# A change to a kernel

A Trainium2 kernel in raw Bass. Each change is traced through the code before it is run; then its result is given, and at the end why.

## The inputs

From the reference program:

~~~python
D_MODEL = 1024
BATCH = 1
SEQ = 512
DEPTH = 2
GROUP_WIDTH = D_MODEL // 4
N_GROUP_HEADS = 4
HEAD_DIM = GROUP_WIDTH // N_GROUP_HEADS
SC_KERNEL = 3
CF_KERNEL = 31
FFN_KERNEL = 3
MOBA_BLOCK = 256
MOBA_TOPK = 3
QUERY_BLOCK = 128
ROPE_THETA = 500000.0
ROPE_DIM = HEAD_DIM // 4
MLA_Q_RANK = 3 * GROUP_WIDTH // 2
MLA_KV_RANK = GROUP_WIDTH // 2
MLA_NOPE_DIM = HEAD_DIM
MLA_ROPE_DIM = HEAD_DIM // 2
MLA_V_DIM = HEAD_DIM
D_FF = ((8 * D_MODEL // 3 + 127) // 128) * 128
EPS = 1e-6
NEG = -1e30
SC_COLS = 3 * GROUP_WIDTH
CF_COLS = 2 * GROUP_WIDTH
MOBA_COLS = 3 * GROUP_WIDTH
MLA_COLS = MLA_Q_RANK + MLA_KV_RANK + MLA_ROPE_DIM
IN_COLS = SC_COLS + CF_COLS + MOBA_COLS + MLA_COLS
SPLITS = (SC_COLS, SC_COLS + CF_COLS, SC_COLS + CF_COLS + MOBA_COLS)
MIX_WIDTH = 4 * GROUP_WIDTH
kernel_name = "hybrid_parallel_conv_moba_mla_block"
_drawn_inputs = setup_inputs
def setup_inputs(seed: int = 0) -> dict:
    key = jax.random.key(seed)
    ks = jax.random.split(key, 20)
    f32 = jnp.float32
    def nrm(k, shape, scale):
        return jax.random.normal(k, shape, f32) * scale
    def gain(k, shape):
        return 1.0 + 0.02 * jax.random.normal(k, shape, f32)
    L = DEPTH
    return {
        "x": jax.random.normal(ks[0], (BATCH, SEQ, D_MODEL), f32),
        "norm_mix_pre": gain(ks[1], (L, D_MODEL)),
        "norm_mix_post": gain(ks[2], (L, D_MODEL)),
        "norm_ffn_pre": gain(ks[3], (L, D_MODEL)),
        "norm_ffn_post": gain(ks[4], (L, D_MODEL)),
        "w_in": nrm(ks[5], (L, D_MODEL, IN_COLS), D_MODEL ** -0.5),
        "conv_a": nrm(ks[6], (L, SC_KERNEL, GROUP_WIDTH), SC_KERNEL ** -0.5),
        "conv_b": nrm(ks[7], (L, CF_KERNEL, GROUP_WIDTH), CF_KERNEL ** -0.5),
        "conv_b_bias": nrm(ks[8], (L, GROUP_WIDTH), 0.01),
        "ln_b_gain": gain(ks[9], (L, GROUP_WIDTH)),
        "ln_b_bias": nrm(ks[10], (L, GROUP_WIDTH), 0.01),
        "mla_q_norm": gain(ks[11], (L, MLA_Q_RANK)),
        "mla_kv_norm": gain(ks[12], (L, MLA_KV_RANK)),
        "w_uq": nrm(ks[13], (L, MLA_Q_RANK, N_GROUP_HEADS * (MLA_NOPE_DIM + MLA_ROPE_DIM)), MLA_Q_RANK ** -0.5),
        "w_ukv": nrm(ks[14], (L, MLA_KV_RANK, N_GROUP_HEADS * (MLA_NOPE_DIM + MLA_V_DIM)), MLA_KV_RANK ** -0.5),
        "w_out": nrm(ks[15], (L, MIX_WIDTH, D_MODEL), MIX_WIDTH ** -0.5),
        "w_ffn_up": nrm(ks[16], (L, D_MODEL, 2 * D_FF), D_MODEL ** -0.5),
        "conv_ffn": nrm(ks[17], (L, FFN_KERNEL, 2 * D_FF), FFN_KERNEL ** -0.5),
        "w_ffn_down": nrm(ks[18], (L, D_FF, D_MODEL), D_FF ** -0.5),
    }
def setup_inputs(seed=0):
    import zlib
    import numpy as np
    out = dict(_drawn_inputs(seed))
    spreads = {}
    factors = {'norm_ffn_post': 3.274,
     'conv_b_bias': 4.33,
     'ln_b_gain': 10.462,
     'ln_b_bias': 35.045,
     'mla_q_norm': 8.0,
     'mla_kv_norm': 8.0}
    for name, (base, spread) in spreads.items():
        noise = np.random.default_rng([zlib.crc32(name.encode()), seed]).standard_normal(out[name].shape)
        drawn = base * np.exp(spread * noise) if base else spread * noise
        out[name] = __import__('jax').numpy.asarray(drawn.astype(out[name].dtype))
    for name, factor in factors.items():
        out[name] = (out[name] * factor).astype(out[name].dtype)
    return out
~~~

## The kernel

This version passes the check below. Parts that the changes do not touch are left out, as marked.

~~~python
import concourse.bass as bass
from concourse import mybir
from contextlib import ExitStack
P = 128
T = 512
TC = T // P
D = 1024
KD = D // P
HALF = D // 2
DEPTH = 2
GW = 256
HEADS = 4
DH = 64
MLA_ROPE = 32
MLA_QK = DH + MLA_ROPE
Q_RANK, KV_RANK = 384, 128
D_FF = 2816
NF = D_FF // P
EPS = 1e-6
MASKED = -1e30
MOBA_SCALE = DH ** -0.5
MLA_SCALE = MLA_QK ** -0.5
CF_TAPS, SC_TAPS, FFN_TAPS = 31, 3, 3
SC0 = 0
CF0 = 3 * GW
MB0 = CF0 + 2 * GW
ML0 = MB0 + 3 * GW
KR0 = ML0 + Q_RANK + KV_RANK
SMALL = []
# ... lines 30 to 34 left out
NSMALL = _at
VC = {n: a for n, a, _ in SMALL}
VC["conv_ffn"] = NSMALL
NVEC = NSMALL + FFN_TAPS * 2 * NF
HALFROWS = NVEC // 2
W_IN_COLS = ([CF0 + GW, CF0, CF0 + GW + P, CF0 + P]
             + [MB0, MB0 + GW, MB0 + P, MB0 + GW + P]
             + [None, None]
             + [ML0 + Q_RANK, KR0 - DH]
             + [ML0, ML0 + P, ML0 + 2 * P]
             + [SC0 + 2 * GW, SC0, SC0 + GW, SC0 + 2 * GW + P, SC0 + P, SC0 + GW + P])
U_VAL = 8
U_KR = 11
U_UKV, U_UR, U_UQ = 21, 22, 23
U_OUT = 24
U_UP = U_OUT + 2 * KD
U_DOWN = U_UP + 2 * NF
NU = U_DOWN + 2 * NF
RAW, SPLIT = 3, 4
LEAD = 3
assert NU % SPLIT == 0
G_CF, G_QK, G_V, G_CKV, G_KR, G_CQ, G_SC = 0, 4, 8, 10, 11, 12, 15
G_MK, G_MV, G_MR, G_MQ, G_PV = 21, 23, 25, 26, 28
G_UP = 36
NG = G_UP + 2 * NF
STAT, SCORE0, PT_BANKS = 4, 5, (2, 3)
RING = (0, 1, 2, 3, 5, 6)
CF_BANK = 7
LATENT_BANKS = (5, 3, 6, 7, 0, 1, 2)
PV_BANKS = (0, 1, 7)
UP_BANKS = (4, 5, 6, 7)
MIX, FFN = 0, 1
def bank_of(g):
    if g < G_MK:
        return RING[g % len(RING)]
    if g < G_PV:
        return LATENT_BANKS[g - G_MK]
    if g < G_UP:
        return PV_BANKS[(g - G_PV) % 3]
    return UP_BANKS[(g - G_UP) % 4]
def bank_user(g):
    if bank_of(g) == CF_BANK:
        return None
    return max(u for u in range(g) if bank_of(u) == bank_of(g))
def y_bank(stage, c):
    return (4 + 2 * c) % 8 if stage == MIX else 2 * c
EVENTS = ["ckv", "cq", "ln"]
SQUARES = dict(ckv=1, cq=3, ln=2)
WIDTH = dict(ckv=KV_RANK, cq=Q_RANK, ln=GW)
NEV = len(EVENTS)
NSQ = sum(SQUARES.values())
NADD = NSQ - NEV
def squares_before(ev):
    return sum(SQUARES[e] for e in EVENTS[:EVENTS.index(ev)])
def adds_before(ev):
    return sum(SQUARES[e] - 1 for e in EVENTS[:EVENTS.index(ev)])
RMS_ORDER = [("y", 0), ("y", 1), ("x", 0), ("x", 1), ("y", 2), ("y", 3), ("x", 2), ("x", 3)]
def rms_no(l, stage, what, c):
    if l < 0:
        return c
    if (l, stage) == (DEPTH - 1, FFN):
        return TC + l * 16 + 8 + c
    return TC + l * 16 + stage * 8 + RMS_ORDER.index((what, c))
CF_VECTOR = {3: 2, 4: 1, 5: 1, 6: 1, 7: 1, 8: 4, 9: 4, 10: 4, 11: 2, 12: 4, 13: 4, 14: 3}
CF_SCALAR = {3: 1, **{g: 3 for g in range(4, 14)}}
assert sum(CF_VECTOR.values()) == CF_TAPS and sum(CF_SCALAR.values()) == CF_TAPS
N_ATT = 2 * HEADS * TC
NPROB = 3
TRAIL = 3
VALUES_AFTER = (3, 5, 6)
ATT_TAIL = TRAIL + 5
def hybrid_trunk_kernel(nc, inp, rope_tables, out):
# ... lines 107 to 109 left out
    ALU = mybir.AluOpType
    ACT = mybir.ActivationFunctionType
    def fp(ap):
        return ap.bitcast(f32)
    with ExitStack() as ctx:
        def sem(name):
            return ctx.enter_context(nc.semaphore(name))
        at = [-(-nc.sbuf_base // 32) * 32]
        def place(name, shape, dt, offset=None, width=4):
            size = width
            for n in shape[1:]:
                size *= n
            if offset is None:
                offset = at[0]
                at[0] += -(-size // 32) * 32
            return nc.alloc_sbuf_tensor_at(name, shape, dt, offset=offset)
        x = place("x", [P, TC, D], f32)
        xn = place("xn", [P, KD, 2, T], f32r)
        slots_at = at[0]
        hid = place("hid", [P, NF, 2, T], f32r)
        SLOT = 2 * T * 4
        raw = place("raw", [P, RAW, 8 * P], f32)
        wsp = place("wsp", [P, SPLIT, 2, 8 * P], f32r)
        ident = place("ident", [P, P], f32)
# ... lines 134 to 162 left out
        Y_SLOT = dict(a=0, b=2, c=4, d=6)
        QM, KM, VM, VL, CQN, CKVN, PT = 8, 10, 12, 14, 16, 19, 16
        def slot(n):
            return slots_at + n * SLOT
        vm = hid[:, VM:VM + 2, :, :].rearrange("p a b t -> p (a b t)").rearrange("p (s c d) -> p s c d", s=2, c=TC)
# ... lines 168 to 172 left out
        def pt_of(h, c, s):
            tile = pt_early if c < 2 else pt_late
            return tile[:, h % 2, s, 0:c + 1, (c % 2) * P:(c % 2 + 1) * P]
        cf_u = place("cf_u", [P, 2, T + CF_TAPS - 1], f32, slot(VL))
        sc_w = place("sc_w", [P, T], f32, slot(VL) + 5120)
        rot = place("rot", [P, 2, T], f32, slot(Y_SLOT["d"]))
        shuf = place("shuf", [P, T], f32, slot(Y_SLOT["d"] + 1))
        cf_th = place("cf_th", [P, 2, T], f32, slot(Y_SLOT["c"]))
        kr = place("kr", [P, 2, T], f32r, slot(Y_SLOT["c"] + 1))
        ml_rot = place("ml_rot", [P, T], f32, slot(Y_SLOT["d"]))
        ml_shuf = place("ml_shuf", [P, T], f32, slot(Y_SLOT["d"]) + 4 * T)
        ln_sq = place("ln_sq", [P, 2, T], f32, slot(Y_SLOT["d"] + 1))
        ml_rope = place("ml_rope", [P, 2, T], f32r, slot(Y_SLOT["d"] + 1))
        cf_tmp = place("cf_tmp", [P, 2, T], f32, slot(CQN + 2))
# ... lines 187 to 191 left out
        ps = ctx.enter_context(nc.psum_tensor("ps", [P, 8, T], f32))
        EV_BANK = dict(ckv=STAT, cq=STAT, ln=CF_BANK)
        EV_SQ = dict(ckv=sq, cq=sq, ln=ln_sq)
        EV_VAR = dict(ckv=var, cq=var, ln=ln_var)
        EV_RSTD = dict(ckv=rstd, cq=rstd, ln=ln_rstd)
# ... lines 197 to 202 left out
        hi_done = sem("hi_done")
# ... lines 204 to 215 left out
        group_done = sem("group_done")
# ... lines 217 to 246 left out
        vm_hi = sem("vm_hi")
        vm_ready = sem("vm_ready")
        vl_hi = sem("vl_hi")
        vl_ready = sem("vl_ready")
        lat_in = sem("lat_in")
        lat_norm = sem("lat_norm")
        lat_hi = sem("lat_hi")
        lat_ready = sem("lat_ready")
        kr_taken = sem("kr_taken")
        kr_done = sem("kr_done")
        kr_hi = sem("kr_hi")
        kr_lo = sem("kr_lo")
        kr_placed = sem("kr_placed")
        keys_moved = sem("keys_moved")
        queries_moved = sem("queries_moved")
# ... lines 262 to 280 left out
        tanh_done = sem("tanh_done")
        f_done = sem("f_done")
        f_hi = sem("f_hi")
        f_ready = sem("f_ready")
        stored = sem("stored")
        def weight_source(l, u):
            if u in (U_VAL, U_VAL + 1):
                r0 = (u - U_VAL) * 4 * P
                v = inp["w_in"][l, r0:r0 + 4 * P, MB0 + 2 * GW:MB0 + 3 * GW]
                return v.rearrange("(k p) n -> p k n", p=P), 4, 2 * P
            if u < U_UKV:
                n = P if u != U_KR else MLA_QK
                v = inp["w_in"][l, :, W_IN_COLS[u]:W_IN_COLS[u] + n]
                return v.rearrange("(k p) n -> p k n", p=P), KD, n
            if u == U_UKV:
                return inp["w_ukv"][l, :, :].rearrange("(k p) n -> p k n", p=P), 1, 2 * GW
            if u < U_OUT:
                c0, n = (GW, P) if u == U_UR else (0, GW)
                return inp["w_uq"][l, :, c0:c0 + n].rearrange("(k p) n -> p k n", p=P), 3, n
            if u < U_UP:
                k = (u - U_OUT) % KD
                return inp["w_out"][l, k * P:(k + 1) * P, :].rearrange("(k p) n -> p k n", p=P), 1, D
            if u < U_DOWN:
                j = u - U_UP
                c0 = (j % 2) * D_FF + (j // 2) * P
                return inp["w_ffn_up"][l, :, c0:c0 + P].rearrange("(k p) n -> p k n", p=P), KD, P
            k = (u - U_DOWN) % NF
            return inp["w_ffn_down"][l, k * P:(k + 1) * P, :].rearrange("(k p) n -> p k n", p=P), 1, D
        def unit_shape(u):
            if u in (U_VAL, U_VAL + 1):
                return 4, 2 * P
            if u == U_KR:
                return KD, MLA_QK
            if u == U_UKV:
                return 1, 2 * GW
            if u in (U_UR, U_UQ):
                return 3, P if u == U_UR else GW
            return (KD, P) if u < U_OUT or U_UP <= u < U_DOWN else (1, D)
        ROWS = 2 * (KD - 1) + 2 * (NF - 1)
        def released(l, u):
            if u < U_UKV:
                return group_done, l * NG + (u + 1 if u != U_VAL else u + 2)
            if u < U_OUT:
                return group_done, l * NG + (G_MR, G_MQ, G_PV)[u - U_UKV]
            if u < U_UP:
                half, k = divmod(u - U_OUT, KD)
                if k == KD - 1:
                    return y_done, l * 2 * TC + 2 * half + 2
                return row_done, l * ROWS + half * (KD - 1) + k + 1
            if u < U_DOWN:
                return group_done, l * NG + G_UP + u - U_UP + 1
            half, k = divmod(u - U_DOWN, NF)
            if k == NF - 1:
                return y_done, l * 2 * TC + TC + 2 * half + 2
            return row_done, l * ROWS + 2 * (KD - 1) + half * (NF - 1) + k + 1
        def weights(u):
            nk, n = unit_shape(u)
            return wsp[:, u % SPLIT, :, 0:nk * n].rearrange("p s (k n) -> p s k n", n=n)
        def split_hi(act, l, u):
            l, u = l + u // NU, u % NU
            if l == DEPTH:
                return
            nk, n = unit_shape(u)
            r, turn = (l * NU + u) % RAW, (l * NU + u) // RAW
            act.wait_ge(raw_in[r], 16 * (turn + 1))
            if l * NU + u >= SPLIT:
                s, count = released(*divmod(l * NU + u - SPLIT, NU))
                act.wait_ge(s, count)
            act.activation(wsp[:, u % SPLIT, 0, 0:nk * n], raw[:, r, 0:nk * n], ACT.Copy).then_inc(hi_done, 1)
        def split_lo(eng, l, u):
            l, u = l + u // NU, u % NU
            if l == DEPTH:
                return
            nk, n = unit_shape(u)
            eng.wait_ge(hi_done, l * NU + u + 1)
            eng.tensor_tensor(wsp[:, u % SPLIT, 1, 0:nk * n], raw[:, (l * NU + u) % RAW, 0:nk * n],
                              fp(wsp[:, u % SPLIT, 0, 0:nk * n]), ALU.subtract).then_inc(lo_done, 1)
        def col(l, name, c=0):
            a = VC[name] + c
            return vec_all[:, l, a:a + 1]
        def xn_at(c, q, s):
            return xn[:, 4 * q:4 * q + 4, s, c * P:(c + 1) * P]
        def xt_at(stage, c, q):
            return ps[:, y_bank(stage, c) + q, :].rearrange("p (k t) -> p k t", t=P)
        def norm_no(l, stage):
            return 2 * l + stage + 1
        block = ctx.enter_context(nc.Block())
        @block.sync
        def _(sp):
            x_v = inp["x"][0, :, :].rearrange("(c p) f -> p c f", p=P)
            def load_x(c):
                sp.dma_start(x[:, c, :], x_v[:, c, :]).then_inc(x_in[c], 16)
            def load(l, u):
                if l * NU + u >= RAW:
                    sp.wait_ge(lo_done, l * NU + u - RAW + 1)
                src, nk, n = weight_source(l, u)
                r = (l * NU + u) % RAW
                dst = raw[:, r, 0:nk * n].rearrange("p (k n) -> p k n", n=n)
                sp.dma_start(dst, src).then_inc(raw_in[r], 16)
            def load_gain(stage, i, name, l):
                sp.dma_start(gains[stage][:, i, :], inp[name][l, :].partition_broadcast(P)).then_inc(gain_in, 16)
            def place_heads(l):
                sp.wait_ge(group_done, l * NG + G_MK)
                sp.wait_ge(kr_lo, l + 1)
                for h in (1, 3):
                    sp.dma_start(fp(ml_k[h][DH:MLA_QK, :, :]), fp(kr[DH:MLA_QK, :, :])).then_inc(kr_placed, 16)
                sp.wait_ge(kn_ready, l * 2 + 2)
                for h in (1, 3):
                    sp.dma_start(fp(ml_k[h][0:DH, :, :]), fp(ml_k[h - 1][DH:P, :, :])).then_inc(keys_moved, 16)
                sp.wait_ge(qn_ready, l * 2 + 2)
                for h in (1, 3):
                    sp.dma_start(fp(ml_q[h][0:DH, :, :]), fp(ml_q[h - 1][DH:P, :, :])).then_inc(queries_moved, 16)
                sp.wait_ge(keys_moved, (l + 1) * 32)
                for h in (0, 2):
                    sp.dma_start(fp(ml_k[h][DH:MLA_QK, :, :]), fp(kr[DH:MLA_QK, :, :])).then_inc(kr_placed, 16)
                sp.wait_ge(rope_ready, l + 1)
                sp.wait_ge(queries_moved, (l + 1) * 32)
# ... lines 398 to 431 left out
        def _(pe):
            def product(dst, a, b, start, stop):
                pe.matmul(dst, a[0], b[0], start=start, stop=False, skip_group_check=True)
                pe.matmul(dst, a[0], b[1], start=False, stop=False, skip_group_check=True)
                return pe.matmul(dst, a[1], b[0], start=False, stop=stop, skip_group_check=True)
            def pair(tile, rows_=slice(0, P)):
                return tile[rows_, 0, :], tile[rows_, 1, :]
            def weights_ready(l, u):
                pe.wait_ge(lo_done, l * NU + u + 1)
            def dense(u, bank, rhs, m=P, c0=0, cols=slice(0, T), ks=None):
                w = weights(u)
                nk = len(rhs)
                for k in ks or range(nk):
                    last = product(ps[0:m, bank, cols], (w[:, 0, k, c0:c0 + m], w[:, 1, k, c0:c0 + m]), rhs[k],
                                   k == 0, k == nk - 1)
                return last
            x_pairs = [pair(xn[:, k]) for k in range(KD)]
            def bank_free(l, g):
                if g < G_QK:
                    s, count = (cf_tanh if g % 2 == 0 else glu_done), l * 2 + g // 2 + 1
                elif g < G_V:
                    s, count = qk_taken, l * 4 + g - G_QK + 1
                elif g < G_CKV:
                    s, count = vm_ready, l * 2 + g - G_V + 1
                elif g == G_CKV:
                    s, count = lat_in, l * 4 + 1
                elif g == G_KR:
                    s, count = kr_taken, l + 1
                elif g < G_SC:
                    s, count = lat_in, l * 4 + g - G_CQ + 2
                elif g < G_MK:
                    c, kind = divmod(g - G_SC, 3)
                    s, count = (sc_gate, sc_prod, sc_val)[kind], l * 2 + c + 1
                elif g < G_MV:
                    s, count = kn_ready, l * 2 + g - G_MK + 1
                elif g < G_MR:
                    s, count = vl_ready, l * 2 + g - G_MV + 1
                elif g == G_MR:
                    s, count = q_taken, l + 1
                elif g < G_PV:
                    s, count = qn_ready, l * 2 + g - G_MQ + 1
                elif g < G_UP:
                    s, count = pv_ready, l * 2 * HEADS + g - G_PV + 1
                else:
                    s, count = taps_done, l * 2 * NF + g - G_UP + 1
                pe.wait_ge(s, count)
            def bank_taken_over(l, g):
                user = bank_user(g)
                if user is not None:
                    bank_free(l, user)
            def transposes_x(n, stage, c):
                pe.wait_ge(xs_done, n * TC + c + 1)
                for q in range(2):
                    for i in range(4):
                        k = 4 * q + i
                        last = pe.transpose(xt_at(stage, c, q)[:, i, :], xs[:, c % 2, k * P:(k + 1) * P], ident[:, :])
                    last.then_inc(xt_done, 1)
            def first_groups(l, n, stage, u0, g0):
                for half in range(2):
                    cols = slice(half * 2 * P, (half + 1) * 2 * P)
                    pe.wait_ge(xl_done, n * 2 * TC + 4 * half + 4)
                    for j in range(4):
                        weights_ready(l, u0 + j)
                        last = dense(u0 + j, bank_of(g0 + j), [(a[:, cols], b[:, cols]) for a, b in x_pairs], cols=cols)
                        if half:
                            last.then_inc(group_done, 1)
                        elif j >= 2:
                            if n == 0:
                                pe.wait_ge(vec_set, DEPTH)
                            transposes_x(n, stage, j)
            def row_product(l, u, k, nk, stage, half):
                weights_ready(l, u)
                w = weights(u)
# ... lines 505 to 514 left out
            def stat(ev, l):
                n = SQUARES[ev]
                if n > 1:
                    pe.wait_ge(add_done, l * NADD + adds_before(ev) + n - 1)
                else:
                    pe.wait_ge(sq_done, l * NSQ + squares_before(ev) + n)
                if ev == "cq":
                    pe.wait_ge(lat_norm, l * 4 + 1)
                elif ev == "ln":
                    pe.wait_ge(cf_cent, l * 2 + 2)
                for c in range(TC):
                    last = pe.matmul(ps[:, EV_BANK[ev], c:c + 1], EV_SQ[ev][:, 0, c * P:(c + 1) * P], ones[:, 0:1],
                                     start=True, stop=True)
                last.then_inc(stat_done, 1)
            def spread(ev, l):
                pe.wait_ge(rstd_done, l * NEV + EVENTS.index(ev) + 1)
                for c in range(TC):
                    last = pe.matmul(ps[:, EV_BANK[ev], c * P:(c + 1) * P], EV_RSTD[ev][:, c:c + 1].to_broadcast([P, P]),
                                     ident[:, :], start=True, stop=True)
                last.then_inc(spread_done, 1)
# ... lines 535 to 540 left out
                last.then_inc(vt_done, 1)
            transposes_x(0, FFN, 0)
            transposes_x(0, FFN, 1)
            for l in range(DEPTH):
                first_groups(l, 2 * l, FFN, 0, 0)
                for g in range(4, G_MK):
                    if g >= len(RING):
                        bank_taken_over(l, g)
                    if g in (G_V, G_V + 1):
                        weights_ready(l, U_VAL + 1)
                        for h in range(2):
                            c = 2 * (g - G_V) + h
                            for k in range(KD):
                                w = weights(U_VAL + k // 4)
                                xk = [xn[:, k, s, c * P:(c + 1) * P] for s in range(2)]
                                last = product(ps[:, bank_of(g), h * GW:(h + 1) * GW], xk,
                                               (w[:, 0, k % 4, :], w[:, 1, k % 4, :]), k == 0, k == KD - 1)
                    else:
                        weights_ready(l, g)
                        if g == 18:
                            dense(g, bank_of(g), x_pairs, ks=range(KD // 2))
                            stat("ln", l)
                            last = dense(g, bank_of(g), x_pairs, ks=range(KD // 2, KD))
                        else:
                            last = dense(g, bank_of(g), x_pairs, m=MLA_QK if g == G_KR else P)
                    last.then_inc(group_done, 1)
                    if g == 13:
                        stat("ckv", l)
                    if g == 16:
                        spread("ckv", l)
                        pe.wait_ge(cf_conv, l + 1)
                        pe.wait_ge(cf_sum, (l + 1) * (CF_TAPS - 1))
                        for c in range(2):
# ... lines 574 to 582 left out
                for i in range(2):
                    g = G_MK + i
                    bank_taken_over(l, g)
                    dense(U_UKV, bank_of(g), [pair(hid[:, CKVN])], c0=i * P).then_inc(group_done, 1)
                wkv = weights(U_UKV)
                for half in range(2):
# ... lines 589 to 592 left out
                    for j in range(2):
                        c = 2 * half + j
                        last = product(ps[:, bank_of(g), j * GW:(j + 1) * GW],
                                       [hid[:, CKVN, s, c * P:(c + 1) * P] for s in range(2)],
                                       [wkv[:, s, 0, GW:2 * GW] for s in range(2)], True, True)
                    last.then_inc(group_done, 1)
                pe.wait_ge(lat_ready, l * 4 + 4)
                latents = [pair(hid[:, CQN + j]) for j in range(3)]
# ... lines 601 to 630 left out
                def transposes(t):
                    c = t % TC
                    pe.wait_ge(prob_done, l * N_ATT + t + 1)
                    if t >= 2:
                        pe.wait_ge(pt_ready, l * N_ATT + t - 1)
                    else:
                        bank_free(l, (G_MQ + 1, G_MK + 1)[t])
                    for kc in range(c + 1):
                        last = pe.transpose(ps[:, PT_BANKS[t % 2], kc * P:(kc + 1) * P],
                                            prob[:, t % NPROB, kc * P:(kc + 1) * P], ident[:, :])
                    last.then_inc(pt_done, 1)
# ... lines 642 to 659 left out
                def keep_clock():
                    pe.matmul(ps[:, STAT, :], hid[:, QM, 0, 0:P], hid[:, KM, 0, :], start=True, stop=True,
                              skip_group_check=True)
# ... lines 663 to 712 left out
            def sums(ev, l):
                for k in range(1, SQUARES[ev]):
                    pool.wait_ge(sq_done, l * NSQ + squares_before(ev) + k + 1)
                    if k > 1:
                        pool.wait_ge(add_done, l * NADD + adds_before(ev) + k - 1)
                    tile = EV_SQ[ev]
                    pool.tensor_tensor(tile[:, 0, :], tile[:, 0, :], tile[:, 1, :], ALU.add).then_inc(add_done, 1)
            def rsqrt(ev, l):
                pool.wait_ge(var_done, l * NEV + EVENTS.index(ev) + 1)
                pool.tensor_tensor(EV_RSTD[ev][:, :], EV_VAR[ev][:, :], power[:, :], ALU.pow).then_inc(rstd_done, 1)
            def token_rsqrt(n):
                i = n % 16
                pool.wait_ge(rms_var, n + 1)
                pool.tensor_tensor(rms_r[:, i:i + 1], rms_v[:, i:i + 1], power[:, 0:1], ALU.pow).then_inc(rms_rstd, 1)
# ... lines 727 to 763 left out
        def _(dve):
            class Steps:
                n = 0
                def mark(self, ins):
                    ins.then_inc(v_step, 1)
                    self.n += 1
                def wait(self):
                    dve.wait_ge(v_step, self.n)
            st = Steps()
            def own(s, count):
                dve.wait_ge(s, count)
            def group_ready(g, l):
                dve.wait_ge(group_done, l * NG + g + 1)
            def token_var(n):
                i = n % 16
                dve.wait_ge(ssq_done, n + 1)
                dve.tensor_scalar(rms_v[:, i:i + 1], ssq[:, i:i + 1], 1.0 / D, EPS, ALU.mult, ALU.add)\
                   .then_inc(rms_var, 1)
            def token_scale(n):
                dve.wait_ge(rms_rstd, n + 1)
                return rms_r[:, n % 16:n % 16 + 1]
            def update(l, stage, c):
                n = l * 2 * TC + stage * TC + c
                r = token_scale(rms_no(l, stage, "y", c))
                b = y_bank(stage, c)
                if n:
                    own(x_done, n)
                dve.scalar_tensor_tensor(yt[:, :, :], ps[:, b:b + 2, :], r,
                                         gains[stage][:, 0, :].rearrange("p (b f) -> p b f", f=HALF),
                                         ALU.mult, ALU.mult).then_inc(yt_done, 1)
                own(yt_done, n + 1)
                dve.tensor_tensor(x[:, c, :], x[:, c, :], yt[:, :, :].rearrange("p b f -> p (b f)"), ALU.add)\
                   .then_inc(x_done, 1)
            def normed(l, stage, c):
                n = norm_no(l, stage)
                r = token_scale(rms_no(l, stage, "x", c))
                if n * TC + c >= 2:
                    dve.wait_ge(xt_done, (n * TC + c - 2) * 2 + 2)
                dve.scalar_tensor_tensor(xs[:, c % 2, :], x[:, c, :], r, gains[stage][:, 1, :], ALU.mult, ALU.mult)\
                   .then_inc(xs_done, 1)
            def normed_lo(l, stage, c):
                n = norm_no(l, stage)
                for q in range(2):
                    dve.wait_ge(xh_done, (n * TC + c) * 2 + q + 1)
                    dve.tensor_tensor(xn_at(c, q, 1), xt_at(stage, c, q), fp(xn_at(c, q, 0)), ALU.subtract)\
                       .then_inc(xl_done, 1)
            def vectors(l):
                dve.wait_ge(vt_done, l + 1)
                st.mark(dve.tensor_copy(vec_all[:, l, :], ps[:, 5 + l, 0:NVEC]))
                st.wait()
                a = VC["conv_b"]
                dve.tensor_scalar(vec_all[:, l, a:a + 2 * CF_TAPS], ps[:, 5 + l, a:a + 2 * CF_TAPS], 0.5, None,
                                  ALU.mult).then_inc(vec_set, 1)
            def start(c):
                return rms_no(-1, FFN, "x", c)
# ... lines 819 to 837 left out
            def event_var(ev, l):
                dve.wait_ge(stat_done, l * NEV + EVENTS.index(ev) + 1)
                dve.tensor_scalar(EV_VAR[ev][:, :], ps[:, EV_BANK[ev], 0:TC], 1.0 / WIDTH[ev], EPS, ALU.mult, ALU.add)\
                   .then_inc(var_done, 1)
            def scale_ready(ev, l):
                dve.wait_ge(spread_done, l * NEV + EVENTS.index(ev) + 1)
            for l in range(DEPTH):
                own(vec_set, l + 1)
                dve.memset(cf_u[:, :, 0:CF_TAPS - 1], 0.0)
                st.mark(dve.memset(sc_u[:, 0:SC_TAPS - 1], 0.0))
                def rotate(e, shuf_, table, half, rows_, g, taken, count):
                    mask = [(j + half) % (2 * half) if j < 2 * half else j for j in range(32)]
                    src = ps[rows_, bank_of(g), :]
                    dve.tensor_tensor(e, src, table[rows_, 0, :], ALU.mult)
                    dve.stream_shuffle(shuf_, src, mask).then_inc(taken, 1)
                    own(taken, count)
                    st.mark(dve.tensor_tensor(shuf_, shuf_, table[rows_, 1, :], ALU.mult))
                    st.wait()
                    return dve.tensor_tensor(e, e, shuf_, ALU.add)
                def rot_lo(n):
                    dve.wait_ge(rot_hi, l * 5 + n + 1)
                    dst, e = hid[:, (QM, KM, QM + 1, KM + 1)[n]], rot[:, n % 2, :]
                    dve.tensor_tensor(dst[:, 1, :], e, fp(dst[:, 0, :]), ALU.subtract).then_inc(qk_ready, 1)
                def group_a_lo(c):
                    dve.wait_ge(y_hi, l * 4 + 3 * c + 1)
                    dst = hid[:, Y_SLOT["a"] + c]
                    dve.tensor_tensor(dst[:, 1, :], sc_w[:, :], fp(dst[:, 0, :]), ALU.subtract).then_inc(y_ready, 1)
                cf_j = 0
                for g in range(G_MK):
                    if g >= 1:
                        split_lo(dve, l, g + LEAD)
                    if g == G_V + 1:
                        rot_lo(3)
                    if G_V < g <= G_V + 2:
                        i = g - 1 - G_V
                        dve.wait_ge(vm_hi, l * 2 + i + 1)
                        dve.tensor_tensor(vm[:, 1, 2 * i:2 * i + 2, :],
                                          ps[:, bank_of(g - 1), :].rearrange("p (c d) -> p c d", c=2),
                                          fp(vm[:, 0, 2 * i:2 * i + 2, :]), ALU.subtract).then_inc(vm_ready, 1)
                    if g == G_KR + 2:
                        dve.wait_ge(kr_hi, l + 1)
                        dve.tensor_tensor(kr[DH:MLA_QK, 1, :], rot[DH:MLA_QK, 0, :], fp(kr[DH:MLA_QK, 0, :]),
                                          ALU.subtract).then_inc(kr_lo, 1)
                    if g in (14, 18):
                        event_var("ckv" if g == 14 else "cq", l)
                    if g == 17:
                        scale_ready("ckv", l)
                        dve.tensor_tensor(lat[:, 3, :], lat[:, 3, :], ps[:, STAT, :], ALU.mult).then_inc(lat_norm, 1)
                    if g == 18:
                        dve.wait_ge(lat_hi, l * 4 + 1)
# ... lines 888 to 1002 left out
                def head_rows(h):
                    return slice(DH * (h % 2), DH * (h % 2) + DH)
# ... lines 1005 to 1068 left out
                def taps(p, half):
                    j = 2 * p + half
                    cc = c_v if half else c_g
                    bank = bank_of(G_UP + j)
                    dve.wait_ge(tap_done, l * 2 * NF + j + 1)
                    st.mark(dve.scalar_tensor_tensor(cc[:, 1:T], ps[:, bank, 0:T - 1],
                                                     col(l, "conv_ffn", 2 * NF + half * NF + p), cc[:, 1:T],
                                                     ALU.mult, ALU.add))
                    st.wait()
                    dve.scalar_tensor_tensor(cc[:, 2:T], ps[:, bank, 0:T - 2], col(l, "conv_ffn", half * NF + p),
                                             cc[:, 2:T], ALU.mult, ALU.add).then_inc(taps_done, 1)
                def hidden_lo(p):
                    dve.wait_ge(f_hi, l * NF + p + 1)
                    dve.tensor_tensor(hid[:, p, 1, :], c_v[:, :], fp(hid[:, p, 0, :]), ALU.subtract)\
                       .then_inc(f_ready, 1)
# ... lines 1084 to 1136 left out
        def _(act):
# ... lines 1138 to 1141 left out
            def square_x(n, c):
                i = n % 16
                if n:
                    act.wait_ge(ssq_done, n)
                act.activation(junk[:, :], x[:, c, :], ACT.Square, accum_out=ssq[:, i:i + 1]).then_inc(ssq_done, 1)
            def square_y(l, stage, c):
                n = rms_no(l, stage, "y", c)
                i = n % 16
                b = y_bank(stage, c)
                act.wait_ge(ssq_done, n)
                act.wait_ge(y_done, l * 2 * TC + stage * TC + c + 1)
                act.activation(junk[:, :].rearrange("p (b f) -> p b f", f=HALF), ps[:, b:b + 2, :], ACT.Square,
                               accum_out=ssq[:, i:i + 1]).then_inc(ssq_done, 1)
            def square_new(l, stage, c):
                act.wait_ge(x_done, l * 2 * TC + stage * TC + c + 1)
                square_x(rms_no(l, stage, "x", c), c)
            def normed_hi(l, stage, c):
                n = norm_no(l, stage)
                for q in range(2):
                    act.wait_ge(xt_done, (n * TC + c) * 2 + q + 1)
                    act.activation(xn_at(c, q, 0), xt_at(stage, c, q), ACT.Copy).then_inc(xh_done, 1)
            def square(ev, k, src, l):
                if k == 0:
                    if ev != "ln" and (l or EVENTS.index(ev)):
                        act.wait_ge(stat_done, l * NEV + EVENTS.index(ev))
                elif k >= 2:
                    act.wait_ge(add_done, l * NADD + adds_before(ev) + k - 1)
                act.activation(EV_SQ[ev][:, min(k, 1), :], src, ACT.Square).then_inc(sq_done, 1)
            def group_ready(g, l):
                act.wait_ge(group_done, l * NG + g + 1)
# ... lines 1172 to 1186 left out
            for l in range(DEPTH):
                act.wait_ge(vec_set, l + 1)
                def rot_hi_part(n):
                    act.wait_ge(rot_done, l * 5 + n + 1)
                    if n < 4:
                        dst, e = hid[:, (QM, KM, QM + 1, KM + 1)[n]], rot[:, n % 2, :]
                    else:
                        dst, e = ml_rope, ml_rot[:, :]
                    act.activation(dst[:, 0, :], e, ACT.Copy).then_inc(rot_hi, 1)
                def group_a_hi(c):
                    act.wait_ge(sc_val, l * 2 + c + 1)
                    act.activation(hid[:, Y_SLOT["a"] + c, 0, :], sc_w[:, :], ACT.Copy).then_inc(y_hi, 1)
                def latent(j, g):
                    group_ready(g, l)
                    act.activation(lat[:, j, :], ps[:, bank_of(g), :], ACT.Copy).then_inc(lat_in, 1)
                cf_j = 0
                for g in range(G_MK):
# ... lines 1204 to 1208 left out
                        act.activation(rot[:, c, :], ps[:, bank_of(g), :], ACT.Tanh, scale=0.5).then_inc(cf_tanh, 1)
                    if G_QK < g <= G_V:
                        rot_hi_part(g - 1 - G_QK)
                    if G_V < g <= G_V + 2:
                        i = g - 1 - G_V
                        group_ready(g - 1, l)
                        act.activation(vm[:, 0, 2 * i:2 * i + 2, :],
                                       ps[:, bank_of(g - 1), :].rearrange("p (c d) -> p c d", c=2),
                                       ACT.Copy).then_inc(vm_hi, 1)
                    for _ in range(CF_SCALAR.get(g, 0)):
                        j, cf_j = cf_j, cf_j + 1
                        if j == 0:
                            act.wait_ge(glu_done, l * 2 + 2)
                            act.activation(cf_out[:, 1, :], cf_u[:, 1, 0:T], ACT.Identity, scale=col(l, "conv_b", 1),
                                           bias=col(l, "conv_b_bias", 1)).then_inc(cf_prod, 1)
# ... lines 1224 to 1227 left out
                                       scale=col(l, "conv_b", 2 * j + 1)).then_inc(cf_prod, 1)
                    if g == G_KR + 1:
                        act.wait_ge(kr_done, l + 1)
                        act.activation(kr[DH:MLA_QK, 0, :], rot[DH:MLA_QK, 0, :], ACT.Copy).then_inc(kr_hi, 1)
                    if g == 11:
                        latent(3, G_CKV)
                    if g in (13, 14, 15):
                        latent(g - 13, g - 1)
                    if g == 12:
                        act.wait_ge(lat_in, l * 4 + 1)
                        square("ckv", 0, lat[:, 3, :], l)
                    if g == 17:
                        act.wait_ge(lat_norm, l * 4 + 1)
                        act.activation(hid[:, CKVN, 0, :], lat[:, 3, :], ACT.Copy, scale=col(l, "mla_kv_norm"))\
                           .then_inc(lat_hi, 1)
                    if g == 16:
                        act.wait_ge(lat_in, l * 4 + 4)
                        for j in range(3):
                            square("cq", j, lat[:, j, :], l)
# ... lines 1247 to 1338 left out
                def first_tap(p, half):
                    j = 2 * p + half
                    group_ready(G_UP + j, l)
                    if p:
                        act.wait_ge(f_ready if half else f_done, l * NF + p)
                    act.activation((c_v if half else c_g)[:, :], ps[:, bank_of(G_UP + j), :], ACT.Copy,
                                   scale=col(l, "conv_ffn", 4 * NF + half * NF + p)).then_inc(tap_done, 1)
                def hidden_hi(p):
                    act.wait_ge(f_done, l * NF + p + 1)
                    act.activation(hid[:, p, 0, :], c_v[:, :], ACT.Copy).then_inc(f_hi, 1)
# ... lines 1349 to 1383 left out
_WEIGHTS = ["x", "w_in", "w_uq", "w_ukv", "w_out", "w_ffn_up", "w_ffn_down",
            "norm_mix_pre", "norm_mix_post", "norm_ffn_pre", "norm_ffn_post"]
ROPE_THETA = 500000.0
def rope_table(dim, first, period, np):
    half = dim // 2
    inv = (1.0 / (np.float32(ROPE_THETA) ** (np.arange(0, dim, 2, dtype=np.float32) / np.float32(dim))))
    ang = np.arange(T, dtype=np.float32)[:, None] * inv.astype(np.float32)[None, :]
    table = np.zeros((2, P, T), np.float32)
    table[0] = 1.0
    for p0 in range(first, P, period):
        for j in range(dim):
            table[0, p0 + j] = np.cos(ang[:, j % half])
            table[1, p0 + j] = np.sin(ang[:, j % half]) * np.float32(-1.0 if j < half else 1.0)
    return table
def kernel(**inputs):
# ... lines 1399 to 1403 left out
    def dram(name, a):
        arrays[name] = a
        return nc.dram_tensor(name, a.shape, mybir.dt.from_np(a.dtype), kind="ExternalInput").ap()
    heads = {"w_uq": np.asarray(inputs["w_uq"]).reshape(DEPTH, Q_RANK, HEADS, MLA_QK),
             "w_ukv": np.asarray(inputs["w_ukv"]).reshape(DEPTH, KV_RANK, HEADS, 2 * DH)}
    by_part = {name: np.concatenate([w[..., 0:DH].reshape(DEPTH, w.shape[1], -1),
                                     w[..., DH:].reshape(DEPTH, w.shape[1], -1)], axis=2)
               for name, w in heads.items()}
    inp = {name: dram(f"in_{name}", np.ascontiguousarray(by_part.get(name, inputs[name]))) for name in _WEIGHTS}
    inp["vectors"] = dram("in_vectors", np.concatenate(
        [np.asarray(inputs[name]).reshape(DEPTH, -1, P) for name in [n for n, _, _ in SMALL] + ["conv_ffn"]], axis=1))
    tables = [dram("rope_moba", rope_table(DH // 4, 0, DH, np)),
              dram("rope_mla", rope_table(MLA_ROPE, 0, MLA_ROPE, np))]
    out = nc.dram_tensor("out_x", (1, T, D), mybir.dt.float32, kind="ExternalOutput").ap()
    hybrid_trunk_kernel(nc, inp, tables, out)
    r = run_bass_kernel_spmd(nc, [arrays], core_ids=[0])
    return r.results[0]["out_x"]
~~~

## The check

Each version is built for the chip and then run in the instruction-level simulator with its race detector on. The run must end, and the outputs must be finite and agree with the reference within bounds. A version can fail by a data race, a semaphore race, a deadlock, NaN or inf, wrong values, a read of memory that it has not written, or a refusal by the build. The simulator fills memory that was never written with NaN and refuses most reads of bytes that still belong to an earlier tile. The race detector takes semaphore waits and drains, with what follows from them, as order. Queue order serves between TensorE's matmuls and transposes, except in the row-tile case below; on another engine it does not order a compute instruction's write after an earlier compute instruction's read, whatever the distance. It also counts as data races, when nothing orders them, two engines on one PSUM bank and 32-partition quadrant, reads included; two matmuls from different row tiles of one tiling mode into one bank and quadrant; and two Pool instructions in which different Q7 cores both read or both write the same 16 partitions, the cores being counted from each operand's start partition. A wait on an engine's compute instruction covers its earlier compute instructions. Most reads of SBUF or PSUM bytes last written under another tensor's name are refused, padding included.

## Change 1, to the kernel above

~~~diff
--- before.py
+++ after.py
@@ -39,12 +39,13 @@
 HALFROWS = NVEC // 2
 W_IN_COLS = ([CF0 + GW, CF0, CF0 + GW + P, CF0 + P]
              + [MB0, MB0 + GW, MB0 + P, MB0 + GW + P]
-             + [None, None]
-             + [ML0 + Q_RANK, KR0 - DH]
+             + [None, None, None]
+             + [ML0 + Q_RANK]
              + [ML0, ML0 + P, ML0 + 2 * P]
              + [SC0 + 2 * GW, SC0, SC0 + GW, SC0 + 2 * GW + P, SC0 + P, SC0 + GW + P])
-U_VAL = 8
-U_KR = 11
+U_VAL, VAL_K = 8, (3, 3, 2)
+U_CKV, U_CQ = U_VAL + len(VAL_K), U_VAL + len(VAL_K) + 1
+VKR = GW + MLA_ROPE
 U_UKV, U_UR, U_UQ = 21, 22, 23
 U_OUT = 24
 U_UP = U_OUT + 2 * KD
@@ -53,18 +54,23 @@
 RAW, SPLIT = 3, 4
 LEAD = 3
 assert NU % SPLIT == 0
-G_CF, G_QK, G_V, G_CKV, G_KR, G_CQ, G_SC = 0, 4, 8, 10, 11, 12, 15
+G_CF, G_QK, G_V, G_CKV, G_KR, G_SC = 0, 4, 8, 10, 12, 15
+G_CQ = (11, 13, 14)
 G_MK, G_MV, G_MR, G_MQ, G_PV = 21, 23, 25, 26, 28
 G_UP = 36
 NG = G_UP + 2 * NF
 STAT, SCORE0, PT_BANKS = 4, 5, (2, 3)
 RING = (0, 1, 2, 3, 5, 6)
 CF_BANK = 7
+VAL_BANKS = (2, 3, STAT, 5)
+LATE_BANKS = {G_CKV: 6, G_CQ[0]: 0, G_KR: 3}
 LATENT_BANKS = (5, 3, 6, 7, 0, 1, 2)
 PV_BANKS = (0, 1, 7)
 UP_BANKS = (4, 5, 6, 7)
 MIX, FFN = 0, 1
 def bank_of(g):
+    if g in LATE_BANKS:
+        return LATE_BANKS[g]
     if g < G_MK:
         return RING[g % len(RING)]
     if g < G_PV:
@@ -72,10 +78,12 @@
     if g < G_UP:
         return PV_BANKS[(g - G_PV) % 3]
     return UP_BANKS[(g - G_UP) % 4]
-def bank_user(g):
-    if bank_of(g) == CF_BANK:
+def banks_of(g):
+    return VAL_BANKS[2 * (g - G_V):2 * (g - G_V) + 2] if g in (G_V, G_V + 1) else (bank_of(g),)
+def bank_user(g, bank):
+    if bank == CF_BANK:
         return None
-    return max(u for u in range(g) if bank_of(u) == bank_of(g))
+    return max((u for u in range(g) if bank in banks_of(u)), default=None)
 def y_bank(stage, c):
     return (4 + 2 * c) % 8 if stage == MIX else 2 * c
 EVENTS = ["ckv", "cq", "ln"]
@@ -177,6 +185,7 @@
         sc_w = place("sc_w", [P, T], f32, slot(VL) + 5120)
         rot = place("rot", [P, 2, T], f32, slot(Y_SLOT["d"]))
         shuf = place("shuf", [P, T], f32, slot(Y_SLOT["d"] + 1))
+        kr_tok = place("kr_tok", [P, TC, MLA_QK], f32, slot(21))
         cf_th = place("cf_th", [P, 2, T], f32, slot(Y_SLOT["c"]))
         kr = place("kr", [P, 2, T], f32r, slot(Y_SLOT["c"] + 1))
         ml_rot = place("ml_rot", [P, T], f32, slot(Y_SLOT["d"]))
@@ -252,6 +261,7 @@
         lat_norm = sem("lat_norm")
         lat_hi = sem("lat_hi")
         lat_ready = sem("lat_ready")
+        kr_copied = sem("kr_copied")
         kr_taken = sem("kr_taken")
         kr_done = sem("kr_done")
         kr_hi = sem("kr_hi")
@@ -284,14 +294,13 @@
         f_ready = sem("f_ready")
         stored = sem("stored")
         def weight_source(l, u):
-            if u in (U_VAL, U_VAL + 1):
-                r0 = (u - U_VAL) * 4 * P
-                v = inp["w_in"][l, r0:r0 + 4 * P, MB0 + 2 * GW:MB0 + 3 * GW]
-                return v.rearrange("(k p) n -> p k n", p=P), 4, 2 * P
+            if U_VAL <= u < U_CKV:
+                k0, nk = sum(VAL_K[:u - U_VAL]), VAL_K[u - U_VAL]
+                v = inp["w_vkr"][l, k0 * P:(k0 + nk) * P, :]
+                return v.rearrange("(k p) n -> p k n", p=P), nk, VKR
             if u < U_UKV:
-                n = P if u != U_KR else MLA_QK
-                v = inp["w_in"][l, :, W_IN_COLS[u]:W_IN_COLS[u] + n]
-                return v.rearrange("(k p) n -> p k n", p=P), KD, n
+                v = inp["w_in"][l, :, W_IN_COLS[u]:W_IN_COLS[u] + P]
+                return v.rearrange("(k p) n -> p k n", p=P), KD, P
             if u == U_UKV:
                 return inp["w_ukv"][l, :, :].rearrange("(k p) n -> p k n", p=P), 1, 2 * GW
             if u < U_OUT:
@@ -307,10 +316,8 @@
             k = (u - U_DOWN) % NF
             return inp["w_ffn_down"][l, k * P:(k + 1) * P, :].rearrange("(k p) n -> p k n", p=P), 1, D
         def unit_shape(u):
-            if u in (U_VAL, U_VAL + 1):
-                return 4, 2 * P
-            if u == U_KR:
-                return KD, MLA_QK
+            if U_VAL <= u < U_CKV:
+                return VAL_K[u - U_VAL], VKR
             if u == U_UKV:
                 return 1, 2 * GW
             if u in (U_UR, U_UQ):
@@ -319,7 +326,7 @@
         ROWS = 2 * (KD - 1) + 2 * (NF - 1)
         def released(l, u):
             if u < U_UKV:
-                return group_done, l * NG + (u + 1 if u != U_VAL else u + 2)
+                return group_done, l * NG + (G_CKV if U_VAL <= u < U_CKV else u if u in (U_CKV, U_CQ) else u + 1)
             if u < U_OUT:
                 return group_done, l * NG + (G_MR, G_MQ, G_PV)[u - U_UKV]
             if u < U_UP:
@@ -362,6 +369,9 @@
             return xn[:, 4 * q:4 * q + 4, s, c * P:(c + 1) * P]
         def xt_at(stage, c, q):
             return ps[:, y_bank(stage, c) + q, :].rearrange("p (k t) -> p k t", t=P)
+        def val_at(i, c0, c1):
+            b = VAL_BANKS[2 * i]
+            return ps[:, b:b + 2, c0:c1]
         def norm_no(l, stage):
             return 2 * l + stage + 1
         block = ctx.enter_context(nc.Block())
@@ -458,7 +468,7 @@
                 elif g == G_KR:
                     s, count = kr_taken, l + 1
                 elif g < G_SC:
-                    s, count = lat_in, l * 4 + g - G_CQ + 2
+                    s, count = lat_in, l * 4 + G_CQ.index(g) + 2
                 elif g < G_MK:
                     c, kind = divmod(g - G_SC, 3)
                     s, count = (sc_gate, sc_prod, sc_val)[kind], l * 2 + c + 1
@@ -475,8 +485,8 @@
                 else:
                     s, count = taps_done, l * 2 * NF + g - G_UP + 1
                 pe.wait_ge(s, count)
-            def bank_taken_over(l, g):
-                user = bank_user(g)
+            def bank_taken_over(l, g, bank=None):
+                user = bank_user(g, bank_of(g) if bank is None else bank)
                 if user is not None:
                     bank_free(l, user)
             def transposes_x(n, stage, c):
@@ -518,7 +528,9 @@
                     pe.wait_ge(add_done, l * NADD + adds_before(ev) + n - 1)
                 else:
                     pe.wait_ge(sq_done, l * NSQ + squares_before(ev) + n)
-                if ev == "cq":
+                if ev == "ckv":
+                    bank_free(l, G_V + 1)
+                elif ev == "cq":
                     pe.wait_ge(lat_norm, l * 4 + 1)
                 elif ev == "ln":
                     pe.wait_ge(cf_cent, l * 2 + 2)
@@ -544,27 +556,33 @@
             for l in range(DEPTH):
                 first_groups(l, 2 * l, FFN, 0, 0)
                 for g in range(4, G_MK):
-                    if g >= len(RING):
+                    if g in (G_V, G_V + 1):
+                        for c, bank in zip((2 * (g - G_V), 2 * (g - G_V) + 1), banks_of(g)):
+                            bank_taken_over(l, g, bank)
+                            for k in range(KD):
+                                if k % 3 == 0:
+                                    weights_ready(l, U_VAL + k // 3)
+                                w = weights(U_VAL + k // 3)
+                                xk = [xn[:, k, s, c * P:(c + 1) * P] for s in range(2)]
+                                last = product(ps[:, bank, 0:VKR], xk,
+                                               (w[:, 0, k % 3, :], w[:, 1, k % 3, :]), k == 0, k == KD - 1)
+                    elif g == G_KR:
                         bank_taken_over(l, g)
-                    if g in (G_V, G_V + 1):
-                        weights_ready(l, U_VAL + 1)
-                        for h in range(2):
-                            c = 2 * (g - G_V) + h
-                            for k in range(KD):
-                                w = weights(U_VAL + k // 4)
-                                xk = [xn[:, k, s, c * P:(c + 1) * P] for s in range(2)]
-                                last = product(ps[:, bank_of(g), h * GW:(h + 1) * GW], xk,
-                                               (w[:, 0, k % 4, :], w[:, 1, k % 4, :]), k == 0, k == KD - 1)
+                        pe.wait_ge(kr_copied, l * 2 + 2)
+                        for c in range(TC):
+                            last = pe.transpose(ps[0:MLA_QK, bank_of(g), c * P:(c + 1) * P], kr_tok[:, c, :], ident[:, :])
                     else:
-                        weights_ready(l, g)
+                        bank_taken_over(l, g)
+                        u = g + 1 if g in (G_CKV, G_CQ[0]) else g
+                        weights_ready(l, u)
                         if g == 18:
                             dense(g, bank_of(g), x_pairs, ks=range(KD // 2))
                             stat("ln", l)
                             last = dense(g, bank_of(g), x_pairs, ks=range(KD // 2, KD))
                         else:
-                            last = dense(g, bank_of(g), x_pairs, m=MLA_QK if g == G_KR else P)
+                            last = dense(u, bank_of(g), x_pairs)
                     last.then_inc(group_done, 1)
-                    if g == 13:
+                    if g == 14:
                         stat("ckv", l)
                     if g == 16:
                         spread("ckv", l)
@@ -871,8 +889,7 @@
                     if G_V < g <= G_V + 2:
                         i = g - 1 - G_V
                         dve.wait_ge(vm_hi, l * 2 + i + 1)
-                        dve.tensor_tensor(vm[:, 1, 2 * i:2 * i + 2, :],
-                                          ps[:, bank_of(g - 1), :].rearrange("p (c d) -> p c d", c=2),
+                        dve.tensor_tensor(vm[:, 1, 2 * i:2 * i + 2, :], val_at(i, 0, GW),
                                           fp(vm[:, 0, 2 * i:2 * i + 2, :]), ALU.subtract).then_inc(vm_ready, 1)
                     if g == G_KR + 2:
                         dve.wait_ge(kr_hi, l + 1)
@@ -1212,9 +1229,9 @@
                     if G_V < g <= G_V + 2:
                         i = g - 1 - G_V
                         group_ready(g - 1, l)
-                        act.activation(vm[:, 0, 2 * i:2 * i + 2, :],
-                                       ps[:, bank_of(g - 1), :].rearrange("p (c d) -> p c d", c=2),
-                                       ACT.Copy).then_inc(vm_hi, 1)
+                        act.activation(kr_tok[:, 2 * i:2 * i + 2, :], val_at(i, VKR - MLA_QK, VKR), ACT.Copy)\
+                           .then_inc(kr_copied, 1)
+                        act.activation(vm[:, 0, 2 * i:2 * i + 2, :], val_at(i, 0, GW), ACT.Copy).then_inc(vm_hi, 1)
                     for _ in range(CF_SCALAR.get(g, 0)):
                         j, cf_j = cf_j, cf_j + 1
                         if j == 0:
@@ -1231,8 +1248,8 @@
                         act.activation(kr[DH:MLA_QK, 0, :], rot[DH:MLA_QK, 0, :], ACT.Copy).then_inc(kr_hi, 1)
                     if g == 11:
                         latent(3, G_CKV)
-                    if g in (13, 14, 15):
-                        latent(g - 13, g - 1)
+                    if g - 1 in G_CQ:
+                        latent(G_CQ.index(g - 1), g - 1)
                     if g == 12:
                         act.wait_ge(lat_in, l * 4 + 1)
                         square("ckv", 0, lat[:, 3, :], l)
@@ -1410,6 +1427,9 @@
                                      w[..., DH:].reshape(DEPTH, w.shape[1], -1)], axis=2)
                for name, w in heads.items()}
     inp = {name: dram(f"in_{name}", np.ascontiguousarray(by_part.get(name, inputs[name]))) for name in _WEIGHTS}
+    w_in = np.asarray(inputs["w_in"])
+    inp["w_vkr"] = dram("in_w_vkr", np.concatenate([w_in[:, :, MB0 + 2 * GW:MB0 + 3 * GW],
+                                                    w_in[:, :, KR0:KR0 + MLA_ROPE]], axis=2))
     inp["vectors"] = dram("in_vectors", np.concatenate(
         [np.asarray(inputs[name]).reshape(DEPTH, -1, P) for name in [n for n, _, _ in SMALL] + ["conv_ffn"]], axis=1))
     tables = [dram("rope_moba", rope_table(DH // 4, 0, DH, np)),
~~~

### Trace

1. The diff in order.
- Constants: units 8, 9, 10 carry values plus KR (VAL_K 3, 3, 2; VKR = 256 + 32 = 288). U_CKV = 11, U_CQ = 12.
- Groups: G_CKV = 10, G_KR = 12, G_CQ = (11, 13, 14).
- Banks: VAL_BANKS (2, 3, 4, 5), LATE_BANKS {10: 6, 11: 0, 12: 3}, `banks_of`, `bank_user(g, bank)`.
- New tile kr_tok at slot 21 and new semaphore kr_copied.
- `weight_source`, `unit_shape`, `released` and `bank_free` follow the new numbering; `val_at` is new.
- PE: the value loop, the KR transposes, `stat("ckv")` moved to g = 14 with an added wait.
- DVE and ACT: vm through `val_at`, the kr_tok copy, the latent order. Host: `w_vkr`.

2. Unit numbering. W_IN_COLS has indices 0-3 CF, 4-7 MoBA, 8-10 None, 11 = `ML0 + Q_RANK`, 12-14 CQ, 15-20 SC. `u = g + 1 if g in (G_CKV, G_CQ[0])` gives group 10 unit 11 and group 11 unit 12, while groups 13 and 14 use units 13 and 14. Every column block meets its group.

3. Sizes. A value unit holds 3*288 = 864 of 1024 columns, or 576 for the last. k0 is 0, 3, 6, and the rows end at 8*128 = 1024. In the loop, k = 0..2 reads unit 8, k = 3..5 unit 9, k = 6, 7 unit 10 with `k % 3` = 0, 1. Each product writes 288 fp32, 1152 B, inside a 2 KiB bank. Each bank holds one accumulation group, started at k == 0, so no has_written bits of another open group are cleared.

4. Weight slots. Units 8, 9, 10 sit in slots 0, 1, 2; units 12, 13, 14 overwrite them. `released` gives l*NG + 10 for all three, so group 9 is done. Unit 11 gives count 11 (group 10 done), unit 12 count 12 (group 11 done), unit 13 count 14. All are the last readers.

5. Can group 8 start? It now needs lo_done of unit 10. DVE splits unit 10 at step g = 7; its hi part needs released(6), group 6 done. Units 11 and 12 need groups 7 and 9, neither of which needs those units. No cycle. The ACT split calls are in left-out lines.

6. Bank owners, run by hand. Groups 4 and 5 take banks 5 and 6 with user None. Group 8: bank 2, user 2, cf_tanh; bank 3, user 3, glu_done l*2+2. Group 8 now needs glu_done earlier than group 9 did, yet ACT already waits for that count at g = 3. Group 9: bank 4, user None; bank 5, user 4, qk_taken l*4+1.

7. Is bank 4 really free with no wait? `transposes_x(n, FFN, 2)` writes banks 4 and 5, read by `normed_hi` on ACT and `normed_lo` on DVE. The second half of first_groups waits `xl_done, n*2*TC + 8`; each xl_done follows its xh_done. The preceding layer's readers precede that chain too. PE has therefore seen bank 4 drained before group 0 finishes.

8. Remaining owners: group 10 bank 6, user 5; group 11 bank 0, user 6; group 12 bank 3, user 8, vm_ready l*2+1; group 13 bank 1, user 7; group 14 bank 2, user 8; group 15 bank 3, user 12, kr_taken; group 16 bank 5, user 9, vm_ready l*2+2; group 17 bank 6, user 10, lat_in 1; groups 18, 19, 20 banks 0, 1, 2, users 11, 13, 14, lat_in 2, 3, 4. For g = 21 to 27 the users are 16, 15, 17, none, 18, 19, 20.

9. Does vm_ready cover the ACT reads? ACT issues kr_tok's copy, then `vm_hi`; DVE waits vm_hi l*2+i+1 before reading. The check lets a wait on one ACT instruction cover its earlier ones, so vm_ready implies both ACT reads finished. It also keeps ACT and DVE apart on each bank pair: while DVE reads 2 and 3, ACT's next value reads go to 4 and 5.

10. STAT is bank 4, so ckv's stat could land on unread values. The line `bank_free(l, G_V + 1)` waits vm_ready l*2+2 and closes this. The later spread waits rstd_done, behind event_var's read; cq's stat waits lat_norm, behind the DVE read of the spread.

11. Moving stat to after group 14: DVE step 14 waits stat_done. Group 14 needs unit 14 (DVE step 11) and vm_ready (step 9). The stat needs sq_done from ACT step 12 and vm_ready from step 10. Nothing waits on DVE step 14 itself.

12. Latent order on ACT: lat[3] at g = 11 gives 1, lat[0] at 12 gives 2, lat[1] at 14 gives 3, lat[2] at 15 gives 4. These match `G_CQ.index(g) + 2`. ACT's `wait_ge(lat_in, l*4+1)` at g = 12 now follows lat[0]'s issue. The Trainium skill's PSUM page calls the ScalarE queue strict FIFO, and all four increments come from ACT, so the first one is lat[3]'s.

13. kr_tok contents: `val_at(i, 192, 288)` is [P, 2, 96] from two adjacent banks into `kr_tok[:, 2i:2i+2, :]`. i = 0, 1 writes all four chunks. Columns 64..95 of it are KR. The transpose of [128, 96] gives PSUM rows 0:96 with KR in rows 64:96 = DH:MLA_QK, where the rotation's `kr` rows lie. PE waits kr_copied l*2+2, both copies. Operands are fp32 like the xs transposes, full K = 128, so no row-tile change.

14. kr_tok placement: 4*96*4 = 1536 B in slot 21 of 0..21, inside hid's region. In layer 1, the older hid[:, 21] readers precede `group_ready(g - 1)`. The bytes are written under kr_tok's name before the read. Where lat and cf_out lie is in left-out lines, so an overlap is undecided. If lat[2] were there, its write at g = 15 follows group 14, after the transposes.

15. KR one step later: ACT's kr_hi at g = 13 and DVE's kr_lo at 14. The rotation itself is in left-out lines. Group 15 now waits kr_taken; its own weights come from DVE step 12, so a rotation tied to G_KR cannot depend on group 15. shuf shares slot 7 with ln_sq; the printed conv schedule still has taps at g = 14, so the ln squares should come later, though their line is unseen.

16. Host: `w_vkr` joins MoBA values with KR0:KR0+32, 288 columns, in fp32. Value arithmetic keeps the same k order; the transpose moves KR without changing it.

17. Weighing: no fault found in printed lines. The riskiest new access is group 9's write to bank 4 followed by ckv's stat there, closed by the xl_done wait and by `bank_free(l, G_V + 1)`. The remaining doubt is what shares slot 21 and the unseen KR rotation. The forecast is a pass.

Verdict before the run: it passes the check (chance of passing: 82 in 100).

### Result

The version passed the check. It also gave the right result on a Trainium2 chip.

## Why change 1 passed

A near version failed with a data race:

~~~text
RaceCondition: Single-core race (core 0)
WRITE(wsp_53) without proper synchronization with prior op READ(wsp_53) which is PE instruction #158, but this WRITE is only synchronized with PE instructions through #156.
Prior Instruction I-849 :  PE Matmult out=[dt.float32@ps_set+768:[[4096, 128], [1, 256]]] in=[dt.float32r@xn_50_set+768:[[8192, 128], [1, 256]], dt.float32r@wsp_53_set+2048:[[8192, 128], [1, 128]]] start_tensor_calc=False stop_tensor_calc=False tile_size=(128, 128) tile_position=(0, 0) 
[cut]
~~~

From that version to this one:

~~~diff
--- before.py
+++ after.py
@@ -327,5 +327,5 @@
         def released(l, u):
             if u < U_UKV:
-                return group_done, l * NG + (G_CKV if U_VAL <= u < U_CKV else u if u <= U_CQ else u + 1)
+                return group_done, l * NG + (G_CKV if U_VAL <= u < U_CKV else u if u in (U_CKV, U_CQ) else u + 1)
             if u < U_OUT:
                 return group_done, l * NG + (G_MR, G_MQ, G_PV)[u - U_UKV]
~~~

The easiest place to break is the early reuse of a weight slot. `split_hi` overwrites slot `u % SPLIT` after waiting on `released` for the unit four before.

Groups 10 and 11 read units 11 and 12, so for those two units a `group_done` count of `u` is exact. Units 0 to 7 are read by the group of their own number and need `u + 1`. The line `u if u in (U_CKV, U_CQ) else u + 1` keeps both. Units 8 to 10 wait for `G_CKV` = 10, that is, group 9 done.

The near version used `u if u <= U_CQ`, which also gave units 0 to 7 a count one too low. Its message fits unit 1. `wsp_53` +2048 is slot 1, since a slot holds 2*1024 elements. The output at +768 is bank 1, column 256, which is group 1's second half. With a count of 1 the write of unit 5 waits only for group 0, and the message puts it behind PE #156 but not the read at #158. The writer's line is cut; it is likely the `split_hi` of unit 5.

The deciding rule comes from the code and the message: a slot may be rewritten only after an increment that covers its last reader. The near version was not run on a chip.

The trace in hindsight. The forecast was right. Step 4 decided the point the near version broke, but it recounted only units 8 to 13. Of the untouched counts of units 0 to 7, where the near version fails, only those of units 6 and 7 were used, in step 5, which rightly read them as groups 6 and 7 done.

Step 11 is false in "Nothing waits on DVE step 14 itself". `event_var("ckv", l)` increments `var_done` there, Pool's `rsqrt` waits on it, and `spread` at g = 16 waits on the resulting `rstd_done`. That step also splits unit 17 for group 17. No cycle follows.

Steps 5, 14 and 15 rested partly on left-out lines: the ACT split calls, the places of `lat` and `cf_out`, and the KR rotation. The pass settles these doubts for the check, and the chip result was right.

To carry over. When units and groups are renumbered so that a group reads a unit of another number, recompute the release count of every unit, the unshifted ones included, against its last reading group.
